# A change to a kernel

A Trainium2 kernel in raw Bass. Each change is traced through the code before it is run; then its result is given, and at the end why.

## The inputs

From the reference program:

~~~python
D_MODEL = 1024
BATCH = 1
SEQ = 256
DEPTH = 1
DEC_BATCH = 1
DEC_SEQ = 64
PAST_LEN = 512
CHUNK = 64
Q_BLOCK = 128
FOX_HD = 64
FOX_HEADS = (D_MODEL // 2) // FOX_HD
FOX_W = FOX_HEADS * FOX_HD
DIFF_HD = 64
DIFF_HEADS = (D_MODEL // 2) // (2 * DIFF_HD)
DIFF_W = DIFF_HEADS * 2 * DIFF_HD
MIX_WIDTH = FOX_W + DIFF_W
OFF_FQ = 0
OFF_FK = OFF_FQ + FOX_W
OFF_FV = OFF_FK + FOX_W
OFF_FF = OFF_FV + FOX_W
OFF_DQ = OFF_FF + FOX_HEADS
OFF_DK = OFF_DQ + DIFF_W
OFF_DV = OFF_DK + DIFF_W
IN_COLS = OFF_DV + DIFF_W
NUM_BUCKETS = 32
MAX_DISTANCE = 128
N_EXPERTS = 32
TOP_K = 4
D_FF = D_MODEL
SWIGLU_LIMIT = 7.0
SWIGLU_ALPHA = 1.702
PLE_DIM = 256
NORM_EPS = 1e-6
SUBLN_EPS = 1e-5
NEG_INF = -1e30
FORGET_BIAS_INIT = 2.0
kernel_name = "fox_diff_hybrid_moe_stream_step"
_drawn_inputs = setup_inputs
def setup_inputs(seed: int = 0) -> dict:
    key = jax.random.key(seed)
    ks = iter(jax.random.split(key, 40))
    f32 = jnp.float32
    def nrm(shape, scale=1.0):
        return jax.random.normal(next(ks), shape, f32) * scale
    inp = {}
    inp["x_prompt"] = nrm((BATCH, SEQ, D_MODEL))
    inp["x_sample"] = nrm((DEC_BATCH, DEC_SEQ, D_MODEL))
    inp["p_prompt"] = nrm((DEPTH, BATCH, SEQ, PLE_DIM))
    inp["p_sample"] = nrm((DEPTH, DEC_BATCH, DEC_SEQ, PLE_DIM))
    inp["cache_fox_k"] = nrm((DEPTH, DEC_BATCH, PAST_LEN, FOX_HEADS, FOX_HD))
    inp["cache_fox_v"] = nrm((DEPTH, DEC_BATCH, PAST_LEN, FOX_HEADS, FOX_HD))
    inp["cache_fox_logf"] = jax.nn.log_sigmoid(FORGET_BIAS_INIT + nrm((DEPTH, DEC_BATCH, PAST_LEN, FOX_HEADS)))
    inp["cache_diff_k"] = nrm((DEPTH, DEC_BATCH, PAST_LEN, DIFF_HEADS, 2, DIFF_HD))
    inp["cache_diff_v"] = nrm((DEPTH, DEC_BATCH, PAST_LEN, DIFF_HEADS, 2 * DIFF_HD))
    inp["g_mix"] = 1.0 + nrm((DEPTH, D_MODEL), 0.02)
    inp["w_in"] = nrm((DEPTH, D_MODEL, IN_COLS), D_MODEL ** -0.5)
    inp["b_forget"] = FORGET_BIAS_INIT + nrm((DEPTH, FOX_HEADS), 0.1)
    inp["diff_lambda"] = nrm((DEPTH, 4, DIFF_HD), 0.1)
    inp["diff_subln_g"] = 1.0 + nrm((DEPTH, 2 * DIFF_HD), 0.02)
    inp["rel_bias_table"] = nrm((NUM_BUCKETS, DIFF_HEADS), 0.1)
    inp["w_o"] = nrm((DEPTH, MIX_WIDTH, D_MODEL), MIX_WIDTH ** -0.5)
    inp["g_ffn"] = 1.0 + nrm((DEPTH, D_MODEL), 0.02)
    inp["w_router"] = nrm((DEPTH, D_MODEL, N_EXPERTS), D_MODEL ** -0.5)
    inp["b_router"] = nrm((DEPTH, N_EXPERTS), 0.01)
    inp["w_gate"] = nrm((DEPTH, N_EXPERTS, D_MODEL, D_FF), D_MODEL ** -0.5)
    inp["b_gate"] = nrm((DEPTH, N_EXPERTS, D_FF), 0.01)
    inp["w_up"] = nrm((DEPTH, N_EXPERTS, D_MODEL, D_FF), D_MODEL ** -0.5)
    inp["b_up"] = nrm((DEPTH, N_EXPERTS, D_FF), 0.01)
    inp["w_down"] = nrm((DEPTH, N_EXPERTS, D_FF, D_MODEL), D_FF ** -0.5)
    inp["b_down"] = nrm((DEPTH, N_EXPERTS, D_MODEL), 0.01)
    inp["g_ple"] = 1.0 + nrm((DEPTH, D_MODEL), 0.02)
    inp["w_ple_gate"] = nrm((DEPTH, D_MODEL, D_MODEL), D_MODEL ** -0.5)
    inp["w_ple_proj"] = nrm((DEPTH, PLE_DIM, D_MODEL), PLE_DIM ** -0.5)
    inp["g_final"] = 1.0 + nrm((D_MODEL,), 0.02)
    return inp
def setup_inputs(seed=0):
    import zlib
    import numpy as np
    out = dict(_drawn_inputs(seed))
    spreads = {}
    factors = {'b_gate': 8.0, 'b_up': 8.0, 'b_down': 8.0, 'g_ple': 44.966, 'g_final': 7.454}
    for name, (base, spread) in spreads.items():
        noise = np.random.default_rng([zlib.crc32(name.encode()), seed]).standard_normal(out[name].shape)
        drawn = base * np.exp(spread * noise) if base else spread * noise
        out[name] = jnp.asarray(drawn.astype(out[name].dtype))
    for name, factor in factors.items():
        out[name] = (out[name] * factor).astype(out[name].dtype)
    return out
~~~

## The kernel

This version passes the check below. Parts that the changes do not touch are left out, as marked.

~~~python
from contextlib import ExitStack
import itertools
import math
import numpy as np
import concourse.bass as bass
from concourse import mybir
F32 = mybir.dt.float32
BF16 = mybir.dt.bfloat16
I32 = mybir.dt.int32
U32 = mybir.dt.uint32
ALU = mybir.AluOpType
ACT = mybir.ActivationFunctionType
AXX = mybir.AxisListType.X
P = 128
D = 1024
DC = D // P
SEQ, DEC, PAST = 256, 64, 512
NTOK = SEQ + DEC
ROWS = [128, 128, 64]
COL = [64, 192, 0]
NT = 3
FH, HD = 8, 64
DH = 4
GW = 512
# ... lines 25 to 29 left out
EPS, SUB_EPS = 1e-6, 1e-5
NE, TOPK = 32, 4
# ... lines 32 to 45 left out
RING = 8
# ... lines 47 to 51 left out
SC = [(0, 128), (128, 384), (384, 960)]
# ... lines 53 to 69 left out
def build(nc, A, O):
    ctx = ExitStack()
    with ctx:
        def sb(name, shape, dt=F32):
            return ctx.enter_context(nc.sbuf_tensor(name, shape, dt))
        def sem(name):
            return ctx.enter_context(nc.semaphore(name))
        ps = ctx.enter_context(nc.psum_tensor("ps", [P, 8, 512], F32))
        psf = ps[:, :, :].rearrange("p b n -> p (b n)")
        ring = sb("ring", [P, RING, DC * 512])
        X = sb("X", [P, NT, D])
        H = sb("H", [P, NT, D])
        hT = sb("hT", [P, DC, NTOK])
        area = sb("area", [P, 9216])
# ... lines 84 to 99 left out
        S = ring[:, 1, 0:4 * SW].rearrange("p (b n) -> p b n", b=4)
# ... lines 101 to 125 left out
        masks = cut(TOPK * NT * NE).rearrange("p (k t n) -> p k t n", k=TOPK, t=NT)
# ... lines 127 to 147 left out
        prow = area[:, 9216 - NT * 256:9216].rearrange("p (t n) -> p t n", t=NT)
        assert a <= 9216 - NT * 256 and all(d % GROUP == GROUP - 2 for d in DOUBLES)
        ident = sb("ident", [P, P])
# ... lines 151 to 153 left out
        gT = sb("gT", [P, 24])
# ... lines 155 to 164 left out
        ss = sb("ss", [P, 4, NT])
# ... lines 166 to 186 left out
        bvec = ring[0:DH, 2, 3072:3840]
        zvec = ring[0:DH, 1, 0:768]
        squares_of = ring[:, 2, 3072:4096].rearrange("p (t n) -> p t n", t=2)
        chunks = ring[:, 3:5, :].rearrange("p b n -> p (b n)")
        wv = piece(0)
# ... lines 192 to 200 stand in the diff
        rows2 = ring[:, 7, 2 * D:3 * D]
        Yg = [ring[:, 4 + t, :].rearrange("p (k n) -> p k n", n=D) for t in range(NT)]
        zrow = ring[:, 2, 3072:3584]
        yscr = nc.dram_tensor("expert_rows", [NTOK * TOPK * 2, GW], F32, kind="Internal").ap()
# ... lines 205 to 207 left out
        x_in, g_in, small_in, vc_in, ff_in, tab_in = [sem(n) for n in ("x_in", "g_in", "small_in", "vc_in", "ff_in", "tab_in")]
        kc_in = [sem("kc_in0"), sem("kc_in1")]
        bias_in, bias_part, rel_out, rel_rows, rel_in, out_dma = [sem(n) for n in ("bias_in", "bias_part", "rel_out", "rel_rows", "rel_in", "out_dma")]
        wqk = [sem(f"wqk{i}") for i in range(CHUNK_SLOTS)]
        wv_in, wout_in = sem("wv_in"), sem("wout_in")
        consts = sem("consts")
        logs_out, logs_in = sem("logs_out"), [sem("logs_in0"), sem("logs_in1")]
        dve_seq, act_seq, pool_seq = sem("dve_seq"), sem("act_seq"), sem("pool_seq")
        sumsq, rstd_ok, rows_ok = sem("sumsq"), sem("rstd_ok"), sem("rows_ok")
        gT_ps, gT_sb = sem("gT_ps"), sem("gT_sb")
        hT_ps, hT_sb = sem("hT_ps"), sem("hT_sb")
        kc_ps, kc_sb = sem("kc_ps"), sem("kc_sb")
        ff_ps, zabs, lse, lf_ok = sem("ff_ps"), sem("zabs"), sem("lse"), sem("lf_ok")
        ct_ps, ct_sb = sem("ct_ps"), sem("ct_sb")
        u_ps, u_sb = sem("u_ps"), sem("u_sb")
        kr_ps, kr_sb = sem("kr_ps"), sem("kr_sb")
        s_ps, s_sb, exp_ok, prob_ok = sem("s_ps"), sem("s_sb"), sem("exp_ok"), sem("prob_ok")
        pt_ps, pt_sb, o_ps, o_sb = sem("pt_ps"), sem("pt_sb"), sem("o_ps"), sem("o_sb")
        sub_ss, sub_rstd, mixed_ok = sem("sub_ss"), sem("sub_rstd"), sem("mixed_ok")
        wo_ps, x1_ok = sem("wo_ps"), sem("x1_ok")
        hn_ps, hn_sb = sem("hn_ps"), sem("hn_sb")
        lg_ps, mask_ok, pos_ps, need_ps, top_ok, w_exp = sem("lg_ps"), sem("mask_ok"), sem("pos_ps"), sem("need_ps"), sem("top_ok"), sem("w_exp")
        y_out = sem("y_out")
        items_ok, scatter_turn = sem("items_ok"), sem("scatter_turn")
        wst = [sem(f"wst{i}") for i in range(RING)]
        piece_used = sem("piece_used")
        pick_ok, sel_ok, rows_ps, num_ps, rows_sb, rownum_ok = [sem(n) for n in ("pick_ok", "sel_ok", "rows_ps", "num_ps", "rows_sb", "rownum_ok")]
        tokT_ps, tok_ok, actT_ps, actT_ok = [sem(n) for n in ("tokT_ps", "tok_ok", "actT_ps", "actT_ok")]
        g_sb, sig_ok, up_sb, act_ok = sem("g_sb"), sem("sig_ok"), sem("up_sb"), sem("act_ok")
# ... lines 237 to 242 stand in the diff
        yg = [[sem(f"yg{i}_{k}") for k in range(TOPK)] for i in range(NT)]
        x2_ok, pT_ps, pT_sb, pj_ps, pj_sb, gt_ps, tg_ok, x3_ok = [sem(n) for n in ("x2_ok", "pT_ps", "pT_sb", "pj_ps", "pj_sb", "gt_ps", "tg_ok", "x3_ok")]
        block = ctx.enter_context(nc.Block())
        OFF_D = OFF_FF + FH
        OFF = {(1, "q"): OFF_D, (1, "k"): OFF_D + GW, (1, "v"): OFF_D + 2 * GW, (0, "q"): 0, (0, "k"): GW, (0, "v"): 2 * GW}
        PRODUCTS = [(1, "q", 0), (1, "k", 0),
# ... lines 249 to 281 left out
        def outs_of(p):
            return [i for i, us in enumerate(OUTS) if 0 <= p < PAIRS and us[0] // 2 == p]
        def lin(i, m, a=0):
            reg, c, step = i
            return c * m + a if reg is None else reg * (step * m) + (c * m + a)
        def item(i, d=0):
            return (i[0], i[1] + d, i[2])
        def at(c):
# ... lines 290 to 299 stand in the diff
        def down(tile, n):
            return tile[n * SLOTS:(n + 1) * SLOTS, :]
        @block.sync
        def _(sp):
            sp.dma_start(X[:, 0:2, :], A["x_prompt"][0].rearrange("(t p) n -> p t n", p=P)).then_inc(x_in, 16)
            sp.dma_start(X[0:DEC, 2, :], A["x_sample"][0]).then_inc(x_in, 16)
            for x, n in enumerate(("cache_fox_k", "cache_diff_k")):
                sp.dma_start(kcache[x], A[n].rearrange(RE[n], p=P)).then_inc(kc_in[x], 16)
            sp.dma_start(wff[:, :, :], w_in[:, :, OFF_FF:OFF_FF + FH]).then_inc(ff_in, 16)
            sp.dma_start(LC[:, :, :], A["cache_fox_logf"][0, 0].rearrange("(t p) h -> p t h", p=P)).then_inc(ff_in, 16)
# ... lines 310 to 313 left out
            def load_values(x):
                sp.dma_start(wv, w_in[:, :, OFF[x, "v"]:OFF[x, "v"] + GW]).then_inc(wv_in, 16)
# ... lines 316 to 320 left out
            for x, n in enumerate(("cache_fox_v", "cache_diff_v")):
                sp.dma_start(vcache[x], A[n].rearrange(RE[n], p=P)).then_inc(vc_in, 16)
            def load(e, s, slot):
                src = wexp[s // 2][bass.ds(e, 1), s % 2].rearrange("a p c n -> (a p) c n") if not isinstance(e, int) else wexp[s // 2][e, s % 2]
                sp.dma_start(piece4(slot), src).then_inc(wst[slot], 16)
            def load_logs(h):
                if h >= 2:
                    sp.wait_ge(s_sb, 2 * DH + h - 1)
                sp.dma_start(logs[:, h % 2, :], cscr[h:h + 1, :].to_broadcast([P, KEYS])).then_inc(logs_in[h % 2], 16)
# ... lines 330 to 335 left out
            sp.dma_start(yscr.rearrange("(p r) n -> p r n", p=P), zrow.unsqueeze(1).to_broadcast([P, NTOK * TOPK * 2 // P, GW])).then_inc(zero_out, 16)
# ... lines 337 to 344 left out
            for h in range(2):
                sp.dma_start(wout[h], w_o[:, :, h * GW:(h + 1) * GW]).then_inc(wout_in, 16)
            sp.wait_ge(kr_ps, 8)
            for r, nm in enumerate(("b_gate", "b_up", "b_down")):
                for k in range(3):
                    sp.dma_start(bias32[k * NE:(k + 1) * NE, r * D:(r + 1) * D], A[nm][0]).then_inc(bias_in, 16)
            sp.dma_start(prow[:, 0:2, :], A["p_prompt"][0, 0].rearrange("(t p) n -> p t n", p=P)).then_inc(tail_in[2], 16)
            sp.dma_start(prow[0:DEC, 2, :], A["p_sample"][0, 0]).then_inc(tail_in[2], 16)
            sp.wait_ge(out_dma, OUT_PRE)
            load(0, 0, 0)
            sp.wait_ge(mixed_ok, 1)
# ... lines 356 to 366 stand in the diff
            sp.wait_ge(items_ok, 1)
            def loaded(i):
                return sp.value_load(loadtab[0:1, bass.ds(lin(i, 1), 1)], min_val=0, max_val=NE - 1)
# ... lines 370 to 385 left out
            def rows_back(t):
                r = ROWS[t]
                src = yscr[2 * t * P * TOPK:2 * (t * P + r) * TOPK, :].rearrange("(p k h) n -> p k (h n)", k=TOPK, h=2)
                sp.wait_ge(piece_used, nl * PPI + (t + 1))
                for k in range(TOPK):
                    sp.dma_start(Yg[t][0:r, k, :], src[:, k, :]).then_inc(yg[t][k], 16)
            w_gate_rows = A["w_ple_gate"][0].rearrange("(c p) n -> p c n", p=P)
# ... lines 393 to 408 stand in the diff
            n = 0
            def link(ins):
                nonlocal n
# ... lines 412 to 417 left out
            link(g.memset(ident[:, :], 1.0))
            tri(ident[:, :], 0, P, ALU.is_equal, 0.0).then_inc(consts, 1)
# ... lines 420 to 427 left out
            g.memset(ones[:, :], 1.0).then_inc(consts, 1)
            def power(tile, width, scale, eps, src_sem, src_n, dst_sem):
                pool.wait_ge(src_sem, src_n)
# ... lines 431 to 437 stand in the diff
            link(g.memset(zvec, 0.0))
            link(g.memset(bvec, 0.0))
            pool.wait_ge(tab_in, 16)
            ranges, first = t5_ranges()
            for b, lo, hi in ranges:
                lo, hi = lo - first, hi - first + 1
                last = g.tensor_scalar(bvec[:, lo:hi], zvec[:, lo:hi], tabT[:, b:b + 1], None, ALU.add)
# ... lines 445 to 448 left out
            g.dma_start(rscr.rearrange("h p n -> p h n")[:, :, 0:768], rvec.unsqueeze(0).to_broadcast([P, DH, 768])).then_inc(rel_rows, 16)
# ... lines 450 to 453 left out
            g.dma_start(O["logf_p"][0, 0].rearrange("(t p) n -> p t n", p=P), LF[:, 0:2, :]).then_inc(out_dma, 16)
            g.dma_start(O["logf_s"][0, 0], LF[0:DEC, 2, :]).then_inc(out_dma, 16)
# ... lines 456 to 459 left out
            for x, nm in ((0, "fv"), (1, "dv")):
                g.dma_start(O[nm + "_p"][0, 0].rearrange("(t p) h -> p t h", p=P), vnew[x][:, 0:2, :]).then_inc(out_dma, 16)
                g.dma_start(O[nm + "_s"][0, 0], vnew[x][0:DEC, 2, :]).then_inc(out_dma, 16)
            pool.wait_ge(kr_sb, 16)
            for x, nm in ((0, "fk"), (1, "dk")):
                g.dma_start(O[nm + "_p"][0, 0].rearrange("(t p) h -> p t h", p=P), krow[x][:, 0:2, :]).then_inc(out_dma, 16)
                g.dma_start(O[nm + "_s"][0, 0], krow[x][0:DEC, 2, :]).then_inc(out_dma, 16)
# ... lines 467 to 488 left out
            with pool.Fori(0, n1) as i:
# ... lines 490 to 492 left out
                g.indirect_dma_start(out=yscr[:, :], out_offset=bass.IndirectOffsetOnAxis(ap=rowi[:, 0:1], axis=0),
                                     in_=yrow, in_offset=None, bounds_check=2 * NTOK * TOPK - 1,
                                     oob_is_err=False).then_inc(y_dma, 16)
# ... lines 496 to 502 stand in the diff
            s = nc.scalar
            n = 0
            def link(ins):
# ... lines 506 to 508 left out
                act_e.wait_ge(act_seq, n)
            for i, nm in enumerate(("g_mix", "g_ffn", "g_ple")):
                s.dma_start(grow[8 * i:8 * i + 8, :], A[nm][0].rearrange("(c p) -> c p", p=P)).then_inc(g_in, 16)
            with nc.allow_non_contiguous_dma(reason="128 table entries, transposed"):
                s.dma_start(tabT[:, :], A["rel_bias_table"].rearrange("b h -> h b")).then_inc(tab_in, 16)
            def squares(k, t):
                r = ROWS[t]
                out = H[0:r, t, :] if k < 2 else Yg[t][0:r, k - 2, :]
                s.activation(out, X[0:r, t, :], ACT.Square, accum_out=ss[0:r, k, t:t + 1]).then_inc(sumsq, 1)
            def evac_T(k, gi):
                for j, c in enumerate((4, 5, 6, 7, 0, 1, 2, 3)):
                    act_e.wait_ge(hT_ps, DC * k + j + 1)
                    s.activation(hT[:, c, :], ps[:, c, 0:NTOK], ACT.Copy, scale=gT[:, 8 * gi + c:8 * gi + c + 1]).then_inc(hT_sb, 1)
            act_e.wait_ge(x_in, 32)
            for t in range(NT):
                squares(0, t)
            s.dma_start(bf[:, :], A["b_forget"].to_broadcast([P, FH])).then_inc(small_in, 16)
            s.dma_start(dlam, A["diff_lambda"].rearrange("a b c -> a (b c)").to_broadcast([P, 4 * HD])).then_inc(small_in, 16)
            s.dma_start(subg[:, :], A["diff_subln_g"].to_broadcast([P, P])).then_inc(small_in, 16)
            s.dma_start(br[:, :], A["b_router"].to_broadcast([P, NE])).then_inc(small_in, 16)
            s.dma_start(gE[:, :, :], A["g_ffn"][0].rearrange("(h p c) -> p h c", h=2, c=QC)).then_inc(small_in, 16)
            s.dma_start(wr[:, :, :], A["w_router"][0].rearrange("(c p) n -> p c n", p=P)).then_inc(small_in, 16)
            act_e.wait_ge(gT_sb, 1)
            evac_T(0, 0)
            act_e.wait_ge(zabs, 1)
            act_e.wait_ge(consts, 2)
            link(s.activation(z[:, 2, :], z[:, 1, :], ACT.Exp, scale=-1.0))
            s.activation(z[:, 3, :], z[:, 2, :], ACT.Ln, bias=ones[:, 0:1]).then_inc(lse, 1)
            def evac_product(i):
                x, kind, m = PRODUCTS[i]
                act_e.wait_ge(u_ps, i + 1)
# ... lines 540 to 552 left out
            act_e.wait_ge(zabs, 2)
            s.activation(lam[:, 2:4], lam[:, 0:2], ACT.Exp).then_inc(lse, 1)
            def evac_PT(i):
                act_e.wait_ge(pt_ps, i + 1)
                if i >= 2:
                    act_e.wait_ge(o_ps, i - 1)
                s.activation(PTs[:, i % 2, 0:384], ps[:, 4, 0:384], ACT.Copy)
                s.activation(PTs[:, i % 2, 384:640], ps[:, 5, 0:256], ACT.Copy)
                s.activation(PTs[0:64, i % 2, 640:704], ps[0:64, 5, 256:320], ACT.Copy).then_inc(pt_sb, 1)
            def evac_O(i):
                act_e.wait_ge(o_ps, i + 1)
                w, c0 = (P, GW + i * P) if i < DH else (HD, (i - DH) * HD)
                for t in range(NT):
                    r = ROWS[t]
                    u = OUTS[i][0]
                    last = s.activation(H[0:r, t, c0:c0 + w], ps[0:r, out_bank(i), t * P:t * P + w], ACT.Copy,
                                        scale=ri[0:r, u, t:t + 1])
                last.then_inc(o_sb, 1)
            def exponents(u):
                act_e.wait_ge(s_sb, u + 1)
# ... lines 573 to 577 left out
            for p in range(PAIRS + 1):
# ... lines 579 to 589 left out
                for j, o in enumerate(outs):
# ... lines 591 to 596 left out
                for i in fills:
                    evac_product(i)
# ... lines 599 to 607 stand in the diff
                s.activation(w4[0:r, t, :], top[0:r, t, 0:TOPK], ACT.Exp, bias=wsum[0:r, 0, t:t + 1],
                             accum_out=wsum[0:r, 1, t:t + 1]).then_inc(w_exp, 1)
            def token_rows(i):
                act_e.wait_ge(rows_ps, lin(i, 1, 1))
                s.activation(tok_rows, ps[:, ROWS_BANK, :], ACT.Copy).then_inc(rows_sb, 1)
            def gate_sigmoid(i):
                act_e.wait_ge(g_sb, lin(i, 1, 1))
                s.activation(sig, gate, ACT.Sigmoid, scale=ALPHA).then_inc(sig_ok, 1)
            def act_columns(i):
                act_e.wait_ge(actT_ps, lin(i, 1, 1))
                s.activation(actT.rearrange("p c n s -> p (c n s)"), ps[:, ACT_BANK, :], ACT.Copy).then_inc(actT_ok, 1)
            def down_rows(i):
                act_e.wait_ge(yrow_free, lin(i, 1, 1))
                s.activation(yrow, ps[:, Y_BANK, :], ACT.Copy).then_inc(y_sb, 1)
            def trip(i, ld=None):
# ... lines 623 to 625 left out
                act_e.wait_ge(piece_used, lin(ld or i, PPI, 6))
                down_rows(i)
            def double(k):
# ... lines 629 to 634 left out
                act_e.wait_ge(lane_ps, 3 * k + 3)
                down_rows(a)
                act_columns(b)
# ... lines 638 to 647 stand in the diff
            n1 = nl + ND
            with act_e.Fori(0, DOUBLES[0] - 1) as j:
                trip((j, 1, 1))
            double(0)
            with act_e.Fori(DOUBLES[0], DOUBLES[1] - 1) as j:
                trip((j, 2, 1), (j, 1, 1))
# ... lines 654 to 700 stand in the diff
            def mm(out, lhsT, rhs, first, last):
                return T.matmul(out, lhsT, rhs, start=first, stop=last)
            pe.wait_ge(consts, 1)
            pe.wait_ge(g_in, 16 * 3)
            T.transpose(ps[:, 7, 0:24], grow[:, :], ident[0:24, 0:24]).then_inc(gT_ps, 1)
            def rows_to_T(k, order, guard):
                for c in order:
# ... lines 708 to 711 left out
                    last.then_inc(hT_ps, 1)
# ... lines 713 to 720 left out
            pe.wait_ge(rows_ok, NT)
            pe.wait_ge(gT_sb, 1)
            rows_to_T(0, (4, 5, 6, 7, 0, 1, 2, 3), lambda c: pe.wait_ge(kc_sb, c + 1) if c < 4 else None)
            cached_keys(1, lambda m: pe.wait_ge(hT_sb, m + 1))
            pe.wait_ge(hT_sb, DC)
# ... lines 726 to 732 left out
            def cumsums():
# ... lines 734 to 749 left out
                mm(ps[0:DEC, 6, q + 2 * FH:q + 3 * FH], upto[0:DEC, 0:DEC], LF[0:DEC, 2, :], False, True).then_inc(ct_ps, 1)
# ... lines 751 to 775 left out
            def scores(p):
                x, m, hb = UNITS[2 * p]
                pe.wait_ge(u_sb, PRODUCTS.index((x, "k", m)) + 1)
# ... lines 779 to 794 left out
            def transpose_probs(i):
# ... lines 796 to 803 left out
                T.transpose(ps[0:DEC, 5, 4 * DEC:5 * DEC], B[0:DEC, 896:960], ident[0:DEC, 0:DEC]).then_inc(pt_ps, 1)
            def values(i):
# ... lines 806 to 818 left out
                mm(ps[0:DEC, b, 2 * P:2 * P + w], PT[0:DEC, 640:704], vnew[x][0:DEC, 2, c0:c0 + w], False, True).then_inc(o_ps, 1)
# ... lines 820 to 866 left out
            def normed_to_T(t):
# ... lines 868 to 870 left out
                for c in range(DC):
                    pe.wait_ge(x1_ok, 2 * t + 1 + c // 4)
                    last = T.transpose(ps[:, 6 + c // 4, (c % 4) * P:(c % 4) * P + r], X[0:r, t, c * P:(c + 1) * P], ident[0:r, 0:r])
                last.then_inc(hn_ps, 1)
            def logits(t):
                r = ROWS[t]
                pe.wait_ge(hn_sb, t + 1)
                pe.wait_ge(x1_ok, t + 1)
# ... lines 879 to 898 stand in the diff
                return mm(ps[0:r, POS_BANKS[t], t * NE:(t + 1) * NE], (ones if t2 < t else below)[0:ROWS[t2], 0:r], mask[0:ROWS[t2], t2, :], t2 == 0, t2 == t)
            def counts(t):
                r = ROWS[t]
# ... lines 902 to 907 stand in the diff
                pe.wait_ge(mask_ok, t + 1)
                if t == 2:
# ... lines 910 to 912 left out
                last = mm(ps[:, TAB_BANK, 0:NE], ones[0:ROWS[t], :], mask[0:ROWS[t], t, :], t == 0, t == NT - 1)
# ... lines 914 to 956 left out
            def trip(i, ld=None):
                ld = ld or i
                pe.wait_ge(tok_ok, lin(i, 1, 1))
# ... lines 960 to 962 left out
                if i is FIRST:
                    tables()
                product(ld, 1, tokT, G_BANK)
                bias(1, U_BANK)
# ... lines 967 to 973 stand in the diff
                gather(item(i, 1))
                pe.wait_ge(act_ok, lin(i, 1, 1))
                columns_of(act, ACT_BANK).then_inc(actT_ps, 1)
                tokens(item(i, 1))
                pe.wait_ge(actT_ok, lin(i, 1, 1))
                product(ld, 4, actT, Y_BANK)
                product(ld, 5, actT, Y_BANK)
            def double(k):
                a, b = at(RIDERS[k] - 1), at(RIDERS[k])
                ld = at(DOUBLES[k])
                pe.wait_ge(tok_ok, a[1] + 1)
# ... lines 985 to 994 left out
                pe.wait_ge(tok_ok, b[1] + 1)
# ... lines 996 to 1008 left out
                columns_of(act, ACT_BANK).then_inc(actT_ps, 1)
# ... lines 1010 to 1012 left out
                rows_of(ld, 4, actT, Y_BANK)
                wait_piece(ld, 5)
                rows_of(ld, 5, actT, Y_BANK).then_inc(lane_ps, 1)
                pe.wait_ge(act_ok, b[1] + 1)
                columns_of(act, ACT_BANK).then_inc(actT_ps, 1)
                pe.wait_ge(y_sb, a[1] + 1)
                bias(2, Y_BANK)
                tokens(item(b, 1))
# ... lines 1021 to 1045 stand in the diff
            n1 = nl + ND
            for c in range(1, DOUBLES[0]):
                trip(at(c))
# ... lines 1049 to 1058 left out
                for d in range(GROUP):
                    trip((j, d + 2, GROUP), (j, d, GROUP))
            for c in range(NE - GROUP, NE - 2):
# ... lines 1062 to 1075 stand in the diff
                    out = ps[:, (0, 6)[t] + h, :] if t < 2 else down(ps[:, Y_BANK, :], h)
                    last = mm(out, down(pickT, h)[:, COL[t]:COL[t] + r], down(yrow, h), True, True)
                last.then_inc(ret_ps, 1)
# ... lines 1079 to 1085 stand in the diff
                for c in range(DC):
                    last = T.transpose(ps[:, 4 + c // 4, (c % 4) * P:(c % 4) * P + r], rows[:, c * P:(c + 1) * P], ident[0:r, 0:r])
                last.then_inc(hT_ps, 1)
            more = pe.value_load(cnti[0:1, 1:2], min_val=0, max_val=EXTRA)
            last_i, last_ld = (more, NE - 1 + ND, 1), (more, NE - 1, 1)
            pe.wait_ge(tok_ok, lin(last_i, 1, 1))
# ... lines 1092 to 1095 left out
            for t in range(NT):
                r = ROWS[t]
                for n in range(2):
                    last = mm(down(ps[:, TAB_BANK, COL[t]:COL[t] + r], n), pick[0:r, t, :], ident[0:r, 0:r], True, True)
            last.then_inc(pickT_ps, 1)
# ... lines 1101 to 1143 stand in the diff
            n = 0
            def link(ins):
                nonlocal n
# ... lines 1147 to 1149 left out
            def scaled_rows(k, t):
                r = ROWS[t]
                dve.wait_ge(rstd_ok, NT * k + t + 1)
# ... lines 1153 to 1156 left out
            V.tensor_copy(gT[:, :], ps[:, 7, 0:24]).then_inc(gT_sb, 1)
            for t in range(NT):
                scaled_rows(0, t).then_inc(rows_ok, 1)
# ... lines 1160 to 1169 left out
            V.scalar_tensor_tensor(z[:, 1, :], z[:, 0, :], -1.0, z[:, 0, :], ALU.mult, ALU.max).then_inc(zabs, 1)
# ... lines 1171 to 1175 left out
            V.tensor_reduce(lam[:, 0:2], dlam.rearrange("p (a n) -> p a n", a=2)[:, :, 0:64], AXX, ALU.add).then_inc(zabs, 1)
# ... lines 1177 to 1180 left out
            V.tensor_copy(cq[0:DEC, 2, :], ps[0:DEC, 6, NTOK + 2 * FH:NTOK + 3 * FH]).then_inc(ct_sb, 1)
# ... lines 1182 to 1187 left out
            def new_key_rows():
                for g8 in range(8):
# ... lines 1190 to 1193 left out
                    V.tensor_copy(krow[x][0:DEC, 2, m * P:(m + 1) * P], ps[0:DEC, g8 % 4, 2 * P:3 * P]).then_inc(kr_sb, 1)
            def scores(u):
# ... lines 1196 to 1203 left out
                for t in range(NT):
                    r = ROWS[t]
                    src, dst = psf[0:r, o + SC[t][0]:o + SC[t][1]], S[0:r, u % 4, SC[t][0]:SC[t][1]]
# ... lines 1207 to 1283 left out
            def add_out(t, h):
                r = ROWS[t]
                dve.wait_ge(wo_ps, 2 * t + h + 1)
                src = ps[0:r, 2 * t + h, :] if t < 2 else down(ps[:, 4, :], h)
# ... lines 1288 to 1426 left out
            V.scalar_tensor_tensor(need, covered, 0.0, need, ALU.is_equal, ALU.mult).then_inc(need_ok, 1)
# ... lines 1428 to 1433 left out
            V.tensor_scalar(pairs, iota_x, rank, need, ALU.is_equal, ALU.mult).then_inc(pair_ok, 1)
# ... lines 1435 to 1495 left out
            def tlink(ins):
                nonlocal cnt_tail
                cnt_tail += 1
                ins.then_inc(dve_seq, 1)
                dve.wait_ge(dve_seq, n0 + cnt_tail)
            def combine(t):
                r = ROWS[t]
                for k in range(TOPK):
                    dve.wait_ge(yg[t][k], 16)
                    ins = V.scalar_tensor_tensor(X[0:r, t, :], Yg[t][0:r, k, :], w4[0:r, t, k:k + 1], X[0:r, t, :], ALU.mult, ALU.add)
                    if k < TOPK - 1:
                        tlink(ins)
                return ins
            def add_returned(t):
                r = ROWS[t]
                dve.wait_ge(ret_ps, t + 1)
                for h in range(2):
                    src = ps[0:r, (0, 6)[t] + h, :] if t < 2 else down(ps[:, Y_BANK, :], h)
                    ins = V.tensor_tensor(X[0:r, t, h * GW:(h + 1) * GW], src, X[0:r, t, h * GW:(h + 1) * GW], ALU.add)
# ... lines 1515 to 1545 stand in the diff
        "cache_diff_v", "g_mix", "w_in", "b_forget", "diff_lambda", "diff_subln_g", "rel_bias_table", "w_o", "g_ffn",
        "w_router", "b_router", "w_gate", "b_gate", "w_up", "b_up", "w_down", "b_down", "g_ple", "w_ple_gate",
        "w_ple_proj", "g_final"]
_OUTS = [("y_prompt", (1, SEQ, D)), ("y_sample", (1, DEC, D)),
         ("fk_p", (1, 1, SEQ, GW)), ("fv_p", (1, 1, SEQ, GW)), ("logf_p", (1, 1, SEQ, FH)),
         ("dk_p", (1, 1, SEQ, GW)), ("dv_p", (1, 1, SEQ, GW)),
         ("fk_s", (1, 1, DEC, GW)), ("fv_s", (1, 1, DEC, GW)), ("logf_s", (1, 1, DEC, FH)),
         ("dk_s", (1, 1, DEC, GW)), ("dv_s", (1, 1, DEC, GW))]
# ... lines 1554 to 1558 left out
    arrays, ins, outs = {}, {}, {}
# ... lines 1560 to 1562 left out
        ins[name] = nc.dram_tensor("in_" + name, arr.shape, F32, kind="ExternalInput").ap()
# ... lines 1564 to 1574 left out
~~~

## The check

Each version is built for the chip and then run in the instruction-level simulator with its race detector on. The run must end, and the outputs must be finite and agree with the reference within bounds. A version can fail by a data race, a semaphore race, a deadlock, NaN or inf, wrong values, a read of memory that it has not written, or a refusal by the build. The simulator fills memory that was never written with NaN and refuses most reads of bytes that still belong to an earlier tile.

## Change 1, to the kernel above

~~~diff
--- before.py
+++ after.py
@@ -192,9 +192,11 @@
         wout = [piece(3), piece(4)]
         hflat = hT[:, :, :].rearrange("p c n -> p (c n)")
         wple = ring[:, 2:4, :].rearrange("p b n -> p (b n)").rearrange("p (c n) -> p c n", c=DC)
-        wproj = hflat[:, 0:2048].rearrange("p (c n) -> p c n", c=2)
-        pT = [hflat[:, 2048:2048 + NTOK], masks.rearrange("p k t n -> p (k t n)")[:, 0:NTOK]]
-        ple = H[:, :, :]
+        wproj = area[:, 0:2048].rearrange("p (c n) -> p c n", c=2)
+        pT = area[:, 2048:2048 + 2 * NTOK].rearrange("p (c n) -> p c n", c=2)
+        ple_pair = area[:, 9216 - NT * 256:9216 - NT * 256 + GW]
+        tailT = ring[:, 0, 0:DC * NTOK].rearrange("p (c n) -> p c n", c=DC)
+        ple_low = ring[0:DEC, 0, DC * NTOK:DC * NTOK + GW]
         pickT = tok_rows[:, 0:NTOK]
         gfin = ring[:, 7, 0:D]
         tsig = ring[:, 7, D:2 * D]
@@ -237,6 +239,7 @@
         lane_ps, tally_ps = sem("lane_ps"), sem("tally_ps")
         zero_ok, zero_out = sem("zero_ok"), sem("zero_out")
         pickw_ok, pickT_ps, pickT_sb, ret_ps = sem("pickw_ok"), sem("pickT_ps"), sem("pickT_sb"), sem("ret_ps")
+        low_ok, dT_ok = sem("low_ok"), sem("dT_ok")
         y_sb, rowi_ok, y_dma, yrow_free = sem("y_sb"), sem("rowi_ok"), sem("y_dma"), sem("yrow_free")
         pair_ok, need_ok, rank_ps, table_ps = sem("pair_ok"), sem("need_ok"), sem("rank_ps"), sem("table_ps")
         tail_in = [sem(f"tail_in{i}") for i in range(4)]
@@ -290,10 +293,17 @@
             return (None, c, 1)
         def slot_of(q):
             return q % RING
+        TAIL = (0, 2, 1)
         def gate_bank(t):
             return (0, 2, 6)[t]
-        def ple_bank(t):
-            return (3, 6, 3)[t]
+        SIDE = ((2, None, 5), (0, 0, 0), (0, 1, 1), (1, 0, 2), (1, 1, 5))
+        def side_result(t, h):
+            return ple_pair if h is None else hflat[:, t * D + h * GW:t * D + (h + 1) * GW]
+        def side(t, h):
+            if t < 2:
+                return side_result(t, h)
+            return ple_pair[0:DEC, :] if h == 0 else ple_low
+        SIDE_BANKS = (5, 4)
         FIRST = at(0)
         G_BANK, U_BANK, Y_BANK, ROWS_BANK, TOK_BANK, ACT_BANK, TAB_BANK, NUM_BANK = range(8)
         POS_BANKS, COUNT_BANK = (5, 5, 3), 4
@@ -356,11 +366,11 @@
             sp.wait_ge(o_ps, NO)
             for q in (1, 2, 5, 6, 7):
                 load(q // PPI, q % PPI, q)
+            sp.wait_ge(bias_part, 1)
+            sp.dma_start(wproj, A["w_ple_proj"][0].rearrange("(c p) n -> p c n", p=P)).then_inc(tail_in[1], 16)
             sp.wait_ge(wo_ps, 2 * NT)
             for q in (3, 4):
                 load(0, q, q)
-            sp.wait_ge(lg_ps, NT)
-            sp.dma_start(wproj, A["w_ple_proj"][0].rearrange("(c p) n -> p c n", p=P)).then_inc(tail_in[1], 16)
             for q in range(RING, GROUP * PPI):
                 sp.wait_ge(piece_used, q - RING + 1)
                 load(q // PPI, q % PPI, slot_of(q))
@@ -393,16 +403,15 @@
             sp.wait_ge(y_dma, nl * 16 + 16 * ND)
             rows_back(0)
             for h in range(2):
-                sp.dma_start(wple[:, h * 4:h * 4 + 4, :], w_gate_rows[:, h * 4:h * 4 + 4, :]).then_inc(tail_in[0], 16)
-            for t in range(1, NT):
-                rows_back(t)
+                sp.dma_start(wple[:, :, h * GW:(h + 1) * GW], w_gate_rows[:, :, h * GW:(h + 1) * GW]).then_inc(tail_in[0], 16)
+                rows_back(TAIL[h + 1])
             sp.wait_ge(piece_used, nl * PPI + 4)
             sp.dma_start(gfin, A["g_final"].rearrange("(a n) -> a n", a=1).to_broadcast([P, D])).then_inc(tail_in[3], 16)
-            sp.wait_ge(rows_ok, 2 * NT + 3)
-            sp.dma_start(O["y_prompt"][0].rearrange("(t p) n -> p t n", p=P), H[:, 0:2, :]).then_inc(y_out, 16)
-            sp.wait_ge(rows_ok, 3 * NT + 1)
-            sp.dma_start(O["y_sample"][0], H[0:DEC, 2, :]).then_inc(y_out, 16)
-            sp.wait_ge(y_out, 32)
+            for n, t in enumerate(TAIL):
+                sp.wait_ge(rows_ok, 2 * NT + 1 + n + 1)
+                dst = O["y_prompt"][0, t * P:(t + 1) * P, :] if t < 2 else O["y_sample"][0]
+                sp.dma_start(dst, H[0:ROWS[t], t, :]).then_inc(y_out, 16)
+            sp.wait_ge(y_out, 16 * NT)
         @block.gpsimd
         def _(pool):
             g = nc.gpsimd
@@ -431,7 +440,8 @@
                 link(g.tensor_scalar(tile, tile, scale, eps, ALU.mult, ALU.add))
                 g.tensor_tensor(tile, tile, half[0:tile.shape[0], 0:width], ALU.pow).then_inc(dst_sem, 1)
             def norm_power(k, t):
-                power(ss[0:ROWS[t], k, t:t + 1], 1, 1.0 / D, EPS, sumsq, NT * k + t + 1, rstd_ok)
+                n = t if k < 2 else TAIL.index(t)
+                power(ss[0:ROWS[t], k, t:t + 1], 1, 1.0 / D, EPS, sumsq, NT * k + n + 1, rstd_ok)
             pool.wait_ge(consts, 2)
             for t in range(NT):
                 norm_power(0, t)
@@ -496,7 +506,7 @@
                 pool.wait_ge(y_dma, i * 16 + 16)
                 pool.sem_inc(yrow_free, 1)
             for k in (2, 3):
-                for t in range(NT):
+                for t in TAIL:
                     norm_power(k, t)
         @block.scalar
         def _(act_e):
@@ -599,9 +609,20 @@
             for j, c in enumerate((4, 5, 6, 7, 0, 1, 2, 3)):
                 act_e.wait_ge(hT_ps, DC + j + 1)
                 s.activation(hT[:, c, :], ps[:, c, 0:NTOK], ACT.Copy).then_inc(hT_sb, 1)
+            act_e.wait_ge(pT_ps, 1)
+            act_e.wait_ge(bias_part, 1)
+            for c in range(2):
+                ins = s.activation(pT[:, c, :], ps[:, SIDE_BANKS[c], 0:NTOK], ACT.Copy)
+            ins.then_inc(pT_sb, 1)
             for t in range(NT):
                 act_e.wait_ge(x1_ok, 2 * (t + 1))
                 squares(1, t)
+            def side_rows(n):
+                t, h, b = SIDE[n]
+                act_e.wait_ge(pj_ps, n + 1)
+                s.activation(side_result(t, h), ps[:, b, :], ACT.Copy).then_inc(pj_sb, 1)
+            for n in range(4):
+                side_rows(n)
             for t in range(NT):
                 r = ROWS[t]
                 act_e.wait_ge(top_ok, t + 1)
@@ -638,10 +659,7 @@
                 act_e.wait_ge(piece_used, PPI * DOUBLES[k] + 6)
                 down_rows(b)
             token_rows(FIRST)
-            act_e.wait_ge(pT_ps, 1)
-            act_e.wait_ge(tok_ok, 1)
-            s.activation(pT[0], ps[:, ACT_BANK, 0:NTOK], ACT.Copy)
-            s.activation(pT[1], ps[:, Y_BANK, 0:NTOK], ACT.Copy).then_inc(pT_sb, 1)
+            side_rows(4)
             trip(FIRST)
             act_e.wait_ge(items_ok, 1)
             nl = act_e.value_load(cnti[0:1, 0:1], min_val=NE - 1, max_val=NE + EXTRA - 1)
@@ -654,47 +672,47 @@
             double(1)
             with act_e.Fori(DOUBLES[1], nl - 1) as j:
                 trip((j, 3, 1), (j, 1, 1))
-            def side_rows(t):
-                act_e.wait_ge(pj_ps, t + 1)
-                if t < 2:
-                    ins = s.activation(ple[:, t, :], psf[:, ple_bank(t) * 512:(ple_bank(t) + 2) * 512], ACT.Copy)
-                else:
-                    for h in range(2):
-                        ins = s.activation(ple[0:DEC, t, h * GW:(h + 1) * GW], down(ps[:, ple_bank(t), :], h), ACT.Copy)
-                ins.then_inc(pj_sb, 1)
             last = (nl, ND, 1)
             gate_sigmoid(last)
             act_e.wait_ge(pickT_ps, 1)
             s.activation(pickT, ps[:, TAB_BANK, 0:NTOK], ACT.Copy).then_inc(pickT_sb, 1)
-            side_rows(0)
             act_columns(last)
-            side_rows(1)
             act_e.wait_ge(piece_used, nl * PPI + 6)
             down_rows(last)
-            side_rows(2)
+            s.activation(ple_low, ple_pair[DEC:P, :], ACT.Copy).then_inc(low_ok, 1)
             def evac_tile(t):
                 r = ROWS[t]
-                act_e.wait_ge(hT_ps, 2 * DC + t + 1)
-                for c in range(DC):
-                    ins = s.activation(hT[:, c, COL[t]:COL[t] + r], ps[:, 4 + c // 4, (c % 4) * P:(c % 4) * P + r],
-                                       ACT.Copy, scale=gT[:, 16 + c:17 + c])
+                act_e.wait_ge(hT_ps, 2 * DC + TAIL.index(t) + 1)
+                for c in range(4 if t == 0 else DC):
+                    src = ps[:, 4 + c // 4, (c % 4) * P:(c % 4) * P + r]
+                    ins = s.activation(tailT[:, c, COL[t]:COL[t] + r], src, ACT.Copy, scale=gT[:, 16 + c:17 + c])
                 ins.then_inc(hT_sb, 1)
+            def sigmoid(t, h):
+                r = ROWS[t]
+                n = TAIL.index(t)
+                act_e.wait_ge(gt_ps, 2 * n + h + 1)
+                if t < 2:
+                    act_e.wait_ge(rstd_ok, 2 * NT + n + 1)
+                src = ps[0:r, gate_bank(t) + h, :] if t < 2 else down(ps[:, gate_bank(t), :], h)
+                s.activation(tsig[0:r, h * GW:(h + 1) * GW], src, ACT.Sigmoid, scale=ss[0:r, 2, t:t + 1] if t < 2 else 1.0).then_inc(tg_ok, 1)
+            def tail_squares(k, t):
+                act_e.wait_ge((x2_ok, x3_ok)[k - 2], TAIL.index(t) + 1)
+                squares(k, t)
             evac_tile(0)
-            for t in range(NT):
-                act_e.wait_ge(x2_ok, t + 1)
-                squares(2, t)
-            for t in range(NT):
-                r = ROWS[t]
-                for h in range(2):
-                    act_e.wait_ge(gt_ps, 2 * t + h + 1)
-                    if t < 2:
-                        act_e.wait_ge(rstd_ok, 2 * NT + t + 1)
-                    src = ps[0:r, gate_bank(t) + h, :] if t < 2 else down(ps[:, gate_bank(t), :], h)
-                    s.activation(tsig[0:r, h * GW:(h + 1) * GW], src, ACT.Sigmoid, scale=ss[0:r, 2, t:t + 1] if t < 2 else 1.0).then_inc(tg_ok, 1)
-                    if h == 0 and t + 1 < NT:
-                        evac_tile(t + 1)
-                act_e.wait_ge(x3_ok, t + 1)
-                squares(3, t)
+            tail_squares(2, 0)
+            tail_squares(2, 2)
+            sigmoid(0, 0)
+            evac_tile(2)
+            sigmoid(0, 1)
+            tail_squares(2, 1)
+            evac_tile(1)
+            tail_squares(3, 0)
+            sigmoid(2, 0)
+            sigmoid(2, 1)
+            tail_squares(3, 2)
+            sigmoid(1, 0)
+            sigmoid(1, 1)
+            tail_squares(3, 1)
         @block.tensor
         def _(pe):
             T = nc.tensor
@@ -879,20 +897,42 @@
                 for c in range(DC):
                     last = mm(ps[0:r, t, 0:NE], hT[:, c, COL[t]:COL[t] + r], wr[:, c, :], c == 0, c == DC - 1)
                 last.then_inc(lg_ps, 1)
+            def side_columns():
+                pe.wait_ge(tail_in[2], 32)
+                for c in range(2):
+                    for t in range(NT):
+                        r = ROWS[t]
+                        last = T.transpose(ps[:, SIDE_BANKS[c], COL[t]:COL[t] + r], prow[0:r, t, c * P:(c + 1) * P], ident[0:r, 0:r])
+                last.then_inc(pT_ps, 1)
+            def side_product(n):
+                t, half_of, b = SIDE[n]
+                r = ROWS[t]
+                for c in range(2):
+                    for h in range(2) if half_of is None else (half_of,):
+                        out = down(ps[:, b, :], h) if half_of is None else ps[:, b, :]
+                        last = mm(out, pT[:, c, COL[t]:COL[t] + r], wproj[:, c, h * GW:(h + 1) * GW], c == 0, c == 1)
+                last.then_inc(pj_ps, 1)
             pe.wait_ge(hT_sb, 2 * DC)
             pe.wait_ge(wout_in, 32)
             project_out(0, 0)
             project_out(0, 1)
+            side_columns()
             project_out(1, 0)
             normed_to_T(0)
             project_out(1, 1)
             pe.wait_ge(small_in, 16 * 6)
             logits(0)
             normed_to_T(1)
+            pe.wait_ge(pT_sb, 1)
             project_out_sample()
             logits(1)
+            pe.wait_ge(tail_in[1], 16)
+            side_product(0)
             normed_to_T(2)
             logits(2)
+            for n in (1, 2):
+                pe.wait_ge(mask_ok, n)
+                side_product(n)
             def positions(t, t2):
                 r = ROWS[t]
                 pe.wait_ge(mask_ok, t2 + 1)
@@ -902,6 +942,7 @@
                 pe.wait_ge(mask_ok, t + 1)
                 return mm(ps[:, COUNT_BANK, NT * NE:NT * NE + 1], mask4[0:r, t, :], ones[0:r, 0:1], t == 0, t == NT - 1)
             pe.wait_ge(x1_ok, 2 * NT)
+            pe.wait_ge(pj_sb, 1)
             for t, t2 in ((0, 0), (1, 0), (1, 1), (2, 0), (2, 1)):
                 positions(t, t2)
             for t in range(NT):
@@ -967,7 +1008,7 @@
                 product(ld, 2, tokT, U_BANK)
                 product(ld, 3, tokT, U_BANK)
                 if i is FIRST:
-                    pe.wait_ge(pT_sb, 1)
+                    pe.wait_ge(pj_sb, 5)
                 else:
                     pe.wait_ge(y_sb, lin(i, 1))
                 bias(2, Y_BANK)
@@ -1021,25 +1062,20 @@
                 pe.wait_ge(actT_ok, b[1] + 1)
                 product(ld, 4, actT, Y_BANK)
                 product(ld, 5, actT, Y_BANK)
-            def side_columns():
-                pe.wait_ge(tail_in[2], 32)
-                for c in range(2):
-                    for t in range(NT):
-                        r = ROWS[t]
-                        last = T.transpose(ps[:, (ACT_BANK, Y_BANK)[c], COL[t]:COL[t] + r], prow[0:r, t, c * P:(c + 1) * P], ident[0:r, 0:r])
-                last.then_inc(pT_ps, 1)
             def tables():
-                side_columns()
                 pe.wait_ge(pair_ok, 1)
                 mm(ps[0:1, TAB_BANK, 128:128 + EXTRA], eid, pairs, True, True)
                 mm(ps[:, TAB_BANK, 160:160 + EXTRA], pair_of, pairs, True, True).then_inc(table_ps, 1)
+            side_product(3)
             pe.wait_ge(rows_ok, 2 * NT)
             gather(FIRST)
+            side_product(4)
             pe.wait_ge(need_ok, 1)
             mm(ps[:, TAB_BANK, 100:101], below[:, :], need, True, True)
             mm(ps[0:1, TAB_BANK, 101:102], need, ones[:, 0:1], True, True).then_inc(rank_ps, 1)
             tokens(FIRST)
             pe.wait_ge(bias_part, 1)
+            pe.wait_ge(pj_sb, 4)
             trip(FIRST)
             pe.wait_ge(items_ok, 1)
             nl = pe.value_load(cnti[0:1, 0:1], min_val=NE - 1, max_val=NE + EXTRA - 1)
@@ -1062,14 +1098,6 @@
                 trip(at(c + 2), at(c))
             with pe.Fori(NE - 2, nl) as j:
                 trip((j, 2, 1), (j, 0, 1))
-            def project_ple(t):
-                r = ROWS[t]
-                b = ple_bank(t)
-                for c in range(2):
-                    for h in range(2):
-                        out = ps[0:r, b + h, :] if t < 2 else down(ps[:, b, :], h)
-                        last = mm(out, pT[c][:, COL[t]:COL[t] + r], wproj[:, c, h * GW:(h + 1) * GW], c == 0, c == 1)
-                last.then_inc(pj_ps, 1)
             def returned(t):
                 r = ROWS[t]
                 for h in range(2):
@@ -1079,7 +1107,7 @@
             def tile_to_T(t):
                 r = ROWS[t]
                 if t < 2:
-                    pe.wait_ge(x2_ok, t + 1)
+                    pe.wait_ge(x2_ok, TAIL.index(t) + 1)
                 else:
                     pe.wait_ge(rows_ok, 2 * NT + 1)
                 rows = X[0:r, t, :] if t < 2 else rows2[0:r, :]
@@ -1101,43 +1129,43 @@
             product(last_ld, 1, tokT, G_BANK)
             bias(1, U_BANK)
             product(last_ld, 2, tokT, U_BANK)
-            pe.wait_ge(tail_in[1], 16)
-            project_ple(0)
             product(last_ld, 3, tokT, U_BANK)
             pe.wait_ge(y_sb, lin(last_i, 1))
             bias(2, Y_BANK)
-            pe.wait_ge(pickT_sb, 1)
-            project_ple(1)
             pe.wait_ge(act_ok, lin(last_i, 1, 1))
             columns_of(act, ACT_BANK).then_inc(actT_ps, 1)
             pe.wait_ge(actT_ok, lin(last_i, 1, 1))
             product(last_ld, 4, actT, Y_BANK)
             product(last_ld, 5, actT, Y_BANK)
-            pe.wait_ge(pj_sb, 2)
+            pe.wait_ge(pickT_sb, 1)
             pe.wait_ge(y_sb, lin(last_i, 1, 1))
             for t in range(NT):
                 returned(t)
-            project_ple(2)
+            def gate_half(t, h):
+                r = ROWS[t]
+                for c in range(DC):
+                    if t == 0 and c == 4:
+                        pe.wait_ge(dT_ok, 1)
+                    last = mm(ps[0:r, gate_bank(t) + h, :], tailT[:, c, COL[t]:COL[t] + r], wple[:, c, h * GW:(h + 1) * GW], c == 0, c == DC - 1)
+                last.then_inc(gt_ps, 1)
             tile_to_T(0)
-            pe.wait_ge(pj_sb, NT)
-            for t in range(NT):
-                r = ROWS[t]
-                pe.wait_ge(hT_sb, 2 * DC + t + 1)
-                if t == 0:
-                    pe.wait_ge(tail_in[0], 32)
-                if t == 2:
-                    for c in range(DC):
-                        for h in range(2):
-                            last = mm(down(ps[:, gate_bank(t), :], h), hT[:, c, 0:DEC], wple[:, c, h * GW:(h + 1) * GW], c == 0, c == DC - 1)
-                            if c == DC - 1:
-                                last.then_inc(gt_ps, 1)
-                    continue
+            pe.wait_ge(hT_sb, 2 * DC + 1)
+            pe.wait_ge(tail_in[0], 16)
+            gate_half(0, 0)
+            tile_to_T(2)
+            pe.wait_ge(tail_in[0], 32)
+            gate_half(0, 1)
+            pe.wait_ge(hT_sb, 2 * DC + 2)
+            for c in range(DC):
+                if c == 4:
+                    tile_to_T(1)
                 for h in range(2):
-                    for c in range(DC):
-                        last = mm(ps[0:r, gate_bank(t) + h, :], hT[:, c, COL[t]:COL[t] + r], wple[:, c, h * GW:(h + 1) * GW], c == 0, c == DC - 1)
-                    last.then_inc(gt_ps, 1)
-                    if h == 0 and t + 1 < NT:
-                        tile_to_T(t + 1)
+                    last = mm(down(ps[:, gate_bank(2), :], h), tailT[:, c, 0:DEC], wple[:, c, h * GW:(h + 1) * GW], c == 0, c == DC - 1)
+                    if c == DC - 1:
+                        last.then_inc(gt_ps, 1)
+            pe.wait_ge(hT_sb, 2 * DC + 3)
+            gate_half(1, 0)
+            gate_half(1, 1)
         @block.vector
         def _(dve):
             V = nc.vector
@@ -1515,31 +1543,37 @@
                 return ins
             def close(t):
                 r = ROWS[t]
-                dve.wait_ge(rstd_ok, 3 * NT + t + 1)
+                dve.wait_ge(rstd_ok, 3 * NT + TAIL.index(t) + 1)
                 V.scalar_tensor_tensor(H[0:r, t, :], X[0:r, t, :], ss[0:r, 3, t:t + 1], gfin[0:r, :], ALU.mult, ALU.mult).then_inc(rows_ok, 1)
+            def side_gate(t, h):
+                r = ROWS[t]
+                c = slice(h * GW, (h + 1) * GW)
+                dve.wait_ge(tg_ok, 2 * TAIL.index(t) + h + 1)
+                tlink(V.tensor_tensor(tsig[0:r, c], side(t, h), tsig[0:r, c], ALU.mult))
+                return V.tensor_tensor(X[0:r, t, c], tsig[0:r, c], X[0:r, t, c], ALU.add)
+            dve.wait_ge(pj_sb, len(SIDE))
             tlink(combine(0))
             add_returned(0).then_inc(x2_ok, 1)
             add_returned(1)
+            dve.wait_ge(hT_ps, 2 * DC + 1)
+            V.tensor_tensor(tailT[:, 4:8, COL[0]:COL[0] + P], ps[:, 5, :].rearrange("p (c n) -> p c n", n=P),
+                            gT[:, 20:24].unsqueeze(2).to_broadcast([P, 4, P]), ALU.mult).then_inc(dT_ok, 1)
             tlink(add_returned(2))
-            for t in range(1, NT):
-                combine(t).then_inc(x2_ok, 1)
-            dve.wait_ge(rstd_ok, NT * 2 + 3)
+            combine(2).then_inc(x2_ok, 1)
+            dve.wait_ge(rstd_ok, 2 * NT + TAIL.index(2) + 1)
             V.tensor_scalar(rows2[0:DEC, :], X[0:DEC, 2, :], ss[0:DEC, 2, 2:3], None, ALU.mult).then_inc(rows_ok, 1)
+            dve.wait_ge(low_ok, 1)
             dve.wait_ge(tail_in[3], 16)
-            for t in range(NT):
-                r = ROWS[t]
-                dve.wait_ge(pj_sb, t + 1)
-                for h in range(2):
-                    dve.wait_ge(tg_ok, 2 * t + h + 1)
-                    c = slice(h * GW, (h + 1) * GW)
-                    tlink(V.tensor_tensor(tsig[0:r, c], ple[0:r, t, c], tsig[0:r, c], ALU.mult))
-                    ins = V.tensor_tensor(X[0:r, t, c], tsig[0:r, c], X[0:r, t, c], ALU.add)
-                    if h == 0:
-                        tlink(ins)
-                        if t > 0:
-                            close(t - 1)
-                ins.then_inc(x3_ok, 1)
-            close(NT - 1)
+            tlink(side_gate(0, 0))
+            combine(1).then_inc(x2_ok, 1)
+            side_gate(0, 1).then_inc(x3_ok, 1)
+            tlink(side_gate(2, 0))
+            close(0)
+            side_gate(2, 1).then_inc(x3_ok, 1)
+            tlink(side_gate(1, 0))
+            close(2)
+            side_gate(1, 1).then_inc(x3_ok, 1)
+            close(1)
 RE = {"cache_fox_k": "a b (t p) h d -> p (a b t) (h d)", "cache_fox_v": "a b (t p) h d -> p (a b t) (h d)",
       "cache_diff_k": "a b (t p) h m d -> p (a b t) (h m d)", "cache_diff_v": "a b (t p) h d -> p (a b t) (h d)"}
 _INS = ["x_prompt", "x_sample", "p_prompt", "p_sample", "cache_fox_k", "cache_fox_v", "cache_fox_logf", "cache_diff_k",
~~~

### Trace

1. The diff in order:
- Names: `wproj` to `area[:, 0:2048]`, `pT` to `area[:, 2048:2688]`, `ple_pair` to `area[:, 8448:8960]`, `tailT` and `ple_low` in ring slot 0, `side_result` in `hflat[:, 0:2048]`.
- New semaphores `low_ok`, `dT_ok`; new order `TAIL = (0, 2, 1)`; `SIDE` with banks 5, 0, 1, 2, 5; `SIDE_BANKS = (5, 4)`.
- SP: `wproj` load after `bias_part`; `wple` split by column halves with `rows_back` between; three output stores.
- Pool: norm order by `TAIL`.
- ACT: early `pT` copy, `side_rows(0..4)`, a copy to `ple_low`, reordered tail.
- PE: early `side_columns` and `side_product`; `gate_half` in the tail; waits on `tail_in[0]` of 16, then 32.
- DVE: a quarter-split evacuation into `tailT`, reordered combine, gate and close.

2. Do ring slot 0 sizes hold? A slot has DC*512 = 4096 floats. `tailT` takes 0..2560, `ple_low` 2560..3072. Both fit and are disjoint. Last expert pieces may lie in slot 0, but `evac_tile(0)` waits `hT_ps` 2*8+1 = 17, raised by `tile_to_T(0)` after products 4 and 5 in PE order, and the Trainium skill says matmuls complete in order. `ple_low` follows `act_e.wait_ge(piece_used, nl * PPI + 6)`. Closed.

3. Is `ple_pair` free when written? It overlays `prow[:, 0:2, :]`. The PE transposes in `side_columns` read that first; `side_product(0)` comes later on PE and ACT waits `pj_ps` 1. The 128 rows of the copy are all written, since `down` fills rows 0..63 and 64..127 of bank 5. Closed.

4. Is hT still read when `side_rows(1)` writes `hflat[:, 0:512]`? `logits(0..2)` are the readers; `side_product(1)` is issued after `logits(2)`, and ACT waits `pj_ps` 2. Later tail columns use `tailT` instead. Closed.

5. Early banks. `side_columns` writes banks 5 and 4 after `hT_sb` 2*DC. `pe.wait_ge(pT_sb, 1)` stands before `project_out_sample`, which uses bank 4, and before `side_product(0)`, bank 5. Positions, in bank 5, follow `pj_sb` 1. `side_product(1)` and (2) in banks 0 and 1 follow `mask_ok` 1 and 2, after DVE has read those logits. Bank 2 for n=3 comes after the counts, which wait `mask_ok` 3. Bank 5 for n=4 follows `rows_ok` 6 and `gather(FIRST)`; the DVE lines reading the positions are left out. Before `trip(FIRST)` stands `pj_sb` 4, before `bias(2, Y_BANK)` `pj_sb` 5, and ACT_BANK is written after that.

6. Could the other users of `area[:, 0:2688]` collide, or `bias_part` come too late? The cuts and the `bias_part` producer are left out; no claim rests on them. Likewise whether DVE needs `w_exp` before ACT passes `side_rows(3)`.

7. Tail counters. Pool processes k=2 in order t=0,2,1 with `sumsq` 7, 8, 9 and k=3 with 10, 11, 12. ACT issues squares (2,0), (2,2), (2,1), (3,0), (3,2), (3,1): the same order. `gt_ps` is 1,2 for t=0, 3,4 for t=2, 5,6 for t=1, matching `2 * n + h + 1`. `rows_ok` reaches 7 with `rows2`, then 8, 9, 10 with close(0), close(2), close(1); SP waits 8, 9, 10 for 0, 2, 1. Counts agree.

8. Is there a cycle in the tail? PE transposes tile 0 after `x2_ok` 1. DVE then waits `hT_ps` 17 and raises `dT_ok`, which PE needs only at c == 4. Tile 2 needs `rows_ok` 7, reached from `x2_ok` 2 through ACT squares and Pool. Tile 1 needs `x2_ok` 3, raised after `side_gate(0, 0)`, which needs `tg_ok` 1 from `sigmoid(0, 0)`. ACT does that before it waits for `x2_ok` 3. `evac_tile(1)` then has its transposes from the middle of tile 2's gate. No cycle.

9. Tail banks. Tile 0's transposes occupy 4 and 5; ACT reads 4 and DVE reads 5, and PE overwrites both after `hT_sb` 17 and `dT_ok`. Tile 1's overwrite follows `hT_sb` 18. Gate bank 6 for tile 2 follows the DVE read of returned rows of tile 1; banks 2 and 3 follow `add_returned(2)`. `tsig` halves are rewritten after `x3_ok` 1 and 2. Each closes.

10. Operands. ACT copies `ple_pair[DEC:P]` from start partition 64 to start 0. DVE's `side(2, 0)` and `ple_low` both start at partition 0, as does `tsig`. The PSUM quarter has one PSUM tensor input. Legal.

11. Which increments can meet the new first wait on `wple`? SP runs, for h=0 and h=1,
`sp.dma_start(wple[:, :, h * GW:(h + 1) * GW], ...).then_inc(tail_in[0], 16)` and then `rows_back(TAIL[h + 1])`. Between the two loads lie `sp.wait_ge(piece_used, nl * PPI + 3)` and the `yg` DMAs. Nothing there waits for `tail_in[0]`, so load 0 may be in flight when load 1 is issued.
PE runs `pe.wait_ge(tail_in[0], 16)` and then `gate_half(0, 0)`, reading `wple[:, c, 0:512]`, the bytes of load 0.

12. Does anything order PE's wait before load 1's issue? Between the two loads SP waits only for `piece_used` nl*6+3, raised by products of the last item; PE's wait comes after the pieces through 5, the returned rows and tile 0. So load 1 normally is in flight or done by then. The Trainium skill (DMA page) says each load is spread over up to 16 engines finishing independently, that completion is not FIFO per issuing engine, and that with two DMAs in flight on one semaphore the early increments of the second can fill the count. For example 10 engines from load 0 and 6 from load 1 give 16 with parts of load 0 absent.

13. Did the old form have this? It waited 32, the sum of both loads, which no mixture can fake. The new 32 before `gate_half(0, 1)` is sound; only the 16 is not. The neighbours `kc_in`, `logs_in` and `yg` hold one semaphore per DMA in flight; `tail_in[0]` now has an intermediate threshold with two. Same queue gives no closing order, by the same page.

14. Weighing: counters, banks and waits of the reordered tail close where printed. The open fault is the wait at 16 on `tail_in[0]`, a wait that increments of two unordered DMAs can satisfy. It exists on every build, since no wait for load 0 on any path separates the two loads, and its consequence would be the matmuls reading unlanded weights. The expected first report is a semaphore race on `tail_in[0]`; a data race on `wple` is the second guess.

Verdict before the run: it fails with a semaphore race (chance of passing: 14 in 100).

### Result

The version failed with a semaphore race.

~~~text
SemaphoreRace: PE (I-4549) waits for semaphore $215 tail_in0 >= 16, which can be met by SP (I-498) (incremented it to 16) and also by SP (I-506) (incremented it to 32): on hardware the wait may pass after either.
~~~

## Trying a fix

Step 11 found it and steps 12 to 14 weigh it: PE I-4549 is the wait for 16 before `gate_half(0, 0)`; SP I-498 and I-506 are the two `wple` loads, raising $215 to 16 and 32. Each half needs its own semaphore, keeping the split.

~~~diff
--- before.py
+++ after.py
@@ -243,5 +243,5 @@
         y_sb, rowi_ok, y_dma, yrow_free = sem("y_sb"), sem("rowi_ok"), sem("y_dma"), sem("yrow_free")
         pair_ok, need_ok, rank_ps, table_ps = sem("pair_ok"), sem("need_ok"), sem("rank_ps"), sem("table_ps")
-        tail_in = [sem(f"tail_in{i}") for i in range(4)]
+        tail_in = [sem(f"tail_in{i}") for i in range(5)]
         yg = [[sem(f"yg{i}_{k}") for k in range(TOPK)] for i in range(NT)]
         x2_ok, pT_ps, pT_sb, pj_ps, pj_sb, gt_ps, tg_ok, x3_ok = [sem(n) for n in ("x2_ok", "pT_ps", "pT_sb", "pj_ps", "pj_sb", "gt_ps", "tg_ok", "x3_ok")]
@@ -404,5 +404,5 @@
             rows_back(0)
             for h in range(2):
-                sp.dma_start(wple[:, :, h * GW:(h + 1) * GW], w_gate_rows[:, :, h * GW:(h + 1) * GW]).then_inc(tail_in[0], 16)
+                sp.dma_start(wple[:, :, h * GW:(h + 1) * GW], w_gate_rows[:, :, h * GW:(h + 1) * GW]).then_inc(tail_in[4 * h], 16)
                 rows_back(TAIL[h + 1])
             sp.wait_ge(piece_used, nl * PPI + 4)
@@ -1154,5 +1154,5 @@
             gate_half(0, 0)
             tile_to_T(2)
-            pe.wait_ge(tail_in[0], 32)
+            pe.wait_ge(tail_in[4], 16)
             gate_half(0, 1)
             pe.wait_ge(hT_sb, 2 * DC + 2)
~~~

Each `wple` half now has one load, one semaphore and one full count of 16, and PE keeps both waits through program order, so later gates see both halves. The patch takes one more semaphore, which should fit the 256 on the core, of which some are reserved. The remaining risk is a second fault hidden behind the first, likely in `area` or `bias_part`, whose users are partly left out. Passing is clearly more likely than not. Chance of passing: 83 in 100.

The patched version passed the check.

The pass confirms that a full count of 16 per half meets the race detector; the patched version was not run on a chip. The patch cures the fault: `tail_in[0]` and `tail_in[4]` each count one load. No overlap is given up, only one more semaphore is used, and `gate_half(0, 0)` still starts on the first half. The second fault that the forecast feared, a guess at left-out lines, did not show.

## Why change 1 failed

The Trainium skill's DMA page gives the deciding rule: with two unordered DMAs in flight on one semaphore, a count below the sum of both does not tell that either has landed. Before the change PE waited for that sum, which no mixture can reach early. A chip could compute wrong values: the page records stale reads from this pattern, here weights not yet landed in `wple`. This kernel was not run on a chip.

The trace in hindsight. The verdict before the run was right. Steps 11 to 13 decided it. Two descriptions are false. Step 1 says "a quarter-split evacuation" and step 10 "The PSUM quarter", but DVE takes `tailT[:, 4:8, ...]` from `ps[:, 5, :]`, four of tile 0's eight chunks, which is half of them and all of bank 5. The legality finding stands. Step 5 puts the positions in bank 5, but by `POS_BANKS, COUNT_BANK = (5, 5, 3), 4` those of tile 2 are in bank 3; the same wait for `pj_sb` 1 stands before them. Steps 5 and 6 left doubts on unprinted lines: DVE's reads of the positions bank, the other `area` users, the producer of `bias_part`, and whether DVE needs `w_exp` early. The patch touches none of them, and the pass settles them for the simulator. The second guess in step 14, a data race on `wple`, was not reported.

To carry over. When a change splits a wait for the sum of several DMAs into earlier partial thresholds, check for each threshold that every load it does not count raises another semaphore, or that the increments of such a load are ordered after that wait or after the increments it counts.
